# A change to a kernel

A Trainium2 kernel in raw Bass. Each change is traced through the code before it is run; then its result is given, and at the end why.

## The inputs

From the reference program:

~~~python
D_MODEL = 1024
BATCH = 1
SEQ = 256
DEPTH = 2
N_MIXERS = 2
N_RET_LAYERS = (DEPTH + 1) // 2
N_MLA_LAYERS = DEPTH // 2
ROPE_BASE = 10000.0
NORM_EPS = 1e-6
RET_HEADS = 4
RET_QK_DIM = D_MODEL // RET_HEADS
RET_V_DIM = 2 * RET_QK_DIM
RET_WIDTH = RET_HEADS * RET_V_DIM
RET_CHUNK = 128
MLA_HEADS = 16
MLA_NOPE = 128
MLA_ROPE = 64
MLA_V = 128
Q_LORA = 3 * D_MODEL // 4
KV_LORA = D_MODEL // 4
MLA_WIDTH = MLA_HEADS * MLA_V
Q_BLOCK = 128
PLE_DIM = 256
DEPTH_2 = 1
CONV_CH = D_MODEL // 2
CONV_K = 31
CONV_GROUPS = 8
POOL_CH = D_MODEL // 2
POOL_WINDOWS = (2, 4, 8, 16)
N_POOL_GROUPS = len(POOL_WINDOWS)
POOL_GROUP_CH = POOL_CH // N_POOL_GROUPS
POOL_GROUP_OUT = D_MODEL // N_POOL_GROUPS
N_BRANCH = 2
COL_A_VAL = CONV_CH
COL_A_GATE = 2 * CONV_CH
COL_POOL = 2 * CONV_CH + POOL_CH
COL_GATE_A = COL_POOL + D_MODEL
IN_COLS = COL_POOL + N_BRANCH * D_MODEL
D_FF = ((8 * D_MODEL // 3 + 127) // 128) * 128
FFN_K = 3
ALPHA = (2.0 * DEPTH_2) ** 0.25
LN_EPS = 1e-5
def setup_inputs(seed=0):
    out = dict(first_inputs(seed))
    for name, value in second_inputs(seed + 1).items():
        if name != "x":
            out[name + "_2"] = value
    return out
def setup_inputs(seed=0):
    import zlib
    import numpy as np
    out = dict(_drawn_inputs(seed))
    spreads = {}
    factors = {'post_norm_g': 2.781,
     'ret_gn_g': 3.234,
     'mla_q_norm_g': 5.723,
     'mla_kv_norm_g': 3.746,
     'b_ada_2': 8.0,
     'w_dw_a_2': 3.903,
     'b_dw_a_2': 8.0,
     'ln_a_g_2': 35.102,
     'ln_a_b_2': 64.0,
     'w_pw_a_2': 3.651,
     'pool_scale_2': 64.0,
     'ln1_b_2': 2.856,
     'b_dw_f_2': 27.409,
     'ln2_b_2': 2.832}
    for name, (base, spread) in spreads.items():
        noise = np.random.default_rng([zlib.crc32(name.encode()), seed]).standard_normal(out[name].shape)
        drawn = base * np.exp(spread * noise) if base else spread * noise
        out[name] = __import__('jax').numpy.asarray(drawn.astype(out[name].dtype))
    for name, factor in factors.items():
        out[name] = (out[name] * factor).astype(out[name].dtype)
    return out
~~~

## The kernel

This version passes the check below. Parts that the changes do not touch are left out, as marked.

~~~python
from contextlib import ExitStack
import numpy as np
import concourse.bass as bass
from concourse import mybir
F32 = mybir.dt.float32
F32R = mybir.dt.float32r
I32 = mybir.dt.int32
ALU = mybir.AluOpType
AX_X = mybir.AxisListType.X
ACT = mybir.ActivationFunctionType
P = 128
T = 256
D = 1024
DT = D // P
RING = 4
AHEAD = 3
RET_HEADS, RET_V = 4, 512
# ... lines 18 to 21 left out
FF_TILES = 22
# ... lines 23 to 36 left out
B_HEAD = 0
# ... lines 38 to 42 left out
B_GRP = B_MG + 2
B_MO = B_GRP + 46
B_PJ1 = B_MO + 16
B_PG1 = B_PJ1 + 2
B_WA = B_PG1 + 8
# ... lines 48 to 50 left out
B_PW = B_POOL + 1
B_WO = B_PW + 4
# ... lines 53 to 58 stand in the diff
A_WP = A_GRP + 24
A_WG = A_WP + 2
A_UP = A_WG + 8
V_HEAD = 0
V_KR = V_HEAD + 2 * RET_HEADS
V_WA = V_KR + 2
V_POOL = V_WA + 4
V_PW = V_POOL + 4
U_PRE0, U_PLE0, U_PRE1, U_QKV, U_PLE1, U_LNA, U_LNB = 0, 2, 4, 6, 8, 10, 12
K_RO, K_PG0, K_MIN, K_MO, K_PG1, K_WO, K_DN = 0, 1, 3, 5, 6, 8, 9
# ... lines 69 to 72 left out
def program(nc, x_in, p_in, pos_in, cols_in, rows_in, mask_in, tri_in, cnt_in, ident_in, swap_in, bias_in, ada_in, w, out):
    ctx = ExitStack()
    with ctx:
        def sb(name, shape, dt=F32):
            return ctx.enter_context(nc.sbuf_tensor(name, shape, dt))
        def sem(name):
            return ctx.enter_context(nc.semaphore(name))
        raw = sb("raw", [P, RING, 1024])
        whi = sb("whi", [P, RING, 1024], F32R)
        wlo = sb("wlo", [P, RING, 1024], F32R)
        ada_raw = sb("ada_raw", [P, 2, 1024])
        ada_acc = sb("ada_acc", [P, 2, 1024])
        X = sb("X", [P, 2, D])
        H = sb("H", [P, DT, 2, T], F32R)
        Y = sb("Y", [P, FF_TILES, 2, T], F32R)
        S = sb("S", [P, 4, 2, T], F32R)
# ... lines 89 to 91 left out
        Z = sb("Z", [P, DT, T])
        G = sb("G", [P, 16, T])
        praw = sb("praw", [P, 2, T])
        WK = sb("WK", [P, 20, T])
        TAB = sb("TAB", [P, 4, T])
# ... lines 97 to 107 left out
        SGT = sb("SGT", [P, 2, 512])
# ... lines 109 to 122 left out
        WT = flat(Z[:]).rearrange("p (t d) -> p t d", t=2)
        ROW_A, ROW_B, ROW_C, ROW_D = (flat(G[:, 4 * n:4 * n + 4, :]) for n in range(4))
        ROW_G1, ROW_G2 = flat(maskd[:]), flat(TAB[:])
        FIRST = (ROW_D, flat(WK[:, 0:4, :]))
        SQ = WK[:, 8:16, :]
# ... lines 128 to 134 left out
        KR = WK[:, 17, :]
        XQ = WK[:, 18:20, :]
        QN, KN = WK[:, 0:4, :], WK[:, 8:12, :]
        QR = WK[:, 12:14, :]
# ... lines 139 to 142 left out
        CI = WK[:, 0:5, :].rearrange("p a t -> p (a t)")[:, 0:4 * 286].rearrange("p (c n) -> p c n", c=4)
        CO = WK[:, 16:20, :]
        U = WK[:, 5:10, :].rearrange("p a t -> p (a t)")[:, 0:4 * 272].rearrange("p (c n) -> p c n", c=4)
# ... lines 146 to 155 left out
        PB = [ctx.enter_context(nc.psum_tensor(f"bank{i}", [P, 1024], F32)) for i in range(4)]
        bank = [PB[i // 2][:, 512 * (i % 2):512 * (i % 2) + 512] for i in range(8)]
        GA, GD = bank[0:2], bank[2:4]
        M0, M1, M2, M3 = bank[4:8]
        raw_loaded = [sem(f"raw_loaded{s}") for s in range(RING)]
# ... lines 161 to 166 stand in the diff
        in_x, in_x1, in_ident = sem("in_x"), sem("in_x1"), sem("in_ident")
# ... lines 168 to 176 left out
        dve_step, wt_ready, turned_psum, turn_hi, turn_lo = (sem("dve_step"), sem("wt_ready"), sem("turned_psum"),
                                                              sem("turn_hi"), sem("turn_lo"))
        shifted_a, shifted_d, g_psum, g_ready = sem("shifted_a"), sem("shifted_d"), sem("g_psum"), sem("g_ready")
        ln1_done, final = sem("ln1_done"), sem("final")
        rope_tmp, rope_ready = sem("rope_tmp"), sem("rope_ready")
        v_ready, at_ready, atm_ready = sem("v_ready"), sem("at_ready"), sem("atm_ready")
        o_ready, o_free = sem("o_ready"), sem("o_free")
        gsq, gstat, groot, grs = sem("gsq"), sem("gstat"), sem("groot"), sem("grs")
        yf_ready, yh_ready, y_ready = sem("yf_ready"), sem("yh_ready"), sem("y_ready")
# ... lines 186 to 188 left out
        sgt_ready = sem("sgt_ready")
# ... lines 190 to 194 left out
        t_psum, pt_ready, mo_psum, mo_gated = sem("t_psum"), sem("pt_ready"), sem("mo_psum"), sem("mo_gated")
# ... lines 196 to 205 left out
        def dcol(name, t):
            return cols[:, bass.ds(t + COLS[name], 1)] if not isinstance(t, int) else col(name, t)
        def pair(a, t):
# ... lines 209 to 214 stand in the diff
            return b[:, 512 * q:512 * q + 512].rearrange("p (k m) -> p k m", k=4)
        def over(a, n):
            return a.unsqueeze(1).to_broadcast([P, n, T])
        def f32(a):
            return a.bitcast(F32)
# ... lines 220 to 228 left out
        def _(sp):
            def load(base, src, n, per=0, i=0):
                s = base % RING
                sp.wait_ge(lo_done, base + 1 + per * i)
                sp.dma_start(raw[:, s, 0:n], src).then_inc(raw_loaded[s], 16)
            def load_loop(base, name, count, per, first=0):
                blocks, n = w[name], w[name].shape[2]
                with sp.Fori(0, count) as i:
                    for j in range(per):
                        load(base + j, blocks[bass.ds(per * i + first + j, 1)].rearrange("b p n -> p (b n)"), n, per, i)
            def load_some(base, name, j0, j1):
# ... lines 240 to 245 stand in the diff
                    load(base + j, w[name][j], 1024)
            def load_all(base, name):
                load_some(base, name, 0, w[name].shape[0])
            def load_first(n, g):
                sp.wait_ge(first_zero, n + 1)
                sp.dma_start(FIRST[n][0:1, :], bias_in[g].unsqueeze(0)).then_inc(first_row, 16)
            def load_row(dst, r, loaded):
                sp.dma_start(dst, rows_in[r].partition_broadcast(P)).then_inc(loaded, 16)
            sp.dma_start(X[:, 0, :], x_in[:, 0, :]).then_inc(in_x, 16)
            sp.dma_start(X[:, 1, :], x_in[:, 1, :]).then_inc(in_x1, 16)
# ... lines 256 to 262 stand in the diff
            load_some(B_RO, "ret_out", 1, 12)
            sp.wait_ge(y_ready, RET_HEADS)
            sp.wait_ge(trig_ready, 2)
# ... lines 266 to 293 left out
            sp.wait_ge(mo_gated, MLA_HEADS + 1)
            load_row(ROW_A, R_POST1, row_a)
            load_some(B_MO, "mla_out", 8, 16)
# ... lines 297 to 304 stand in the diff
            load_all(B_PW, "pw")
            load_some(B_WO, "mix", 0, 7)
            sp.wait_ge(merged_t, 4)
            load_row(ROW_A, R_LN1G, row_a)
# ... lines 309 to 315 stand in the diff
            load_all(B_DN, "down")
            finish(sp)
        @block.tensor
        def _(pe):
            mm = nc.tensor.matmul
            def products(base, parts, per=0, i=0, before=()):
                s = base % RING
                pe.wait_ge(lo_done, base + RING + 1 + per * i)
                for n, (t, a, o, start, stop) in enumerate(parts):
                    if n < len(before) and before[n]:
                        pe.wait_ge(*before[n])
                    c = slice(t * P, t * P + P)
                    mm(o, whi[:, s, c], a[:, 0, :], start=start, stop=False)
                    mm(o, whi[:, s, c], a[:, 1, :], start=False, stop=False)
                    last = mm(o, wlo[:, s, c], a[:, 0, :], start=False, stop=stop)
# ... lines 331 to 337 stand in the diff
                    c = slice(k * P, k * P + P)
                    last = mm(o[:, tok(t)], raw[:, s, c], WT[:, t, c], start=(k == 0), stop=(k == 7))
                if t == 1:
                    last.then_inc(pe_done, 1)
            def strip(base, o, a, per=0, i=0, before=()):
                products(base, [(k, a[:, k, :, :], o, k == 0, k == 7) for k in range(8)], per, i, before)
            def free_a(k, per=0, i=0):
                pe.wait_ge(act_free, k + 1 + per * i)
                return GA[k % 2]
            def free_d(k, per=0, i=0):
                pe.wait_ge(dve_free, k + 1 + per * i)
                return GD[k % 2]
            def halves(b):
                return b[:, 0:T], b[:, T:2 * T]
            def h_waits(u):
                return [(turn_lo, 2 * u + 3)] + [None] * 3 + [(turn_lo, 2 * u + 4)]
            def loaded(base):
                pe.wait_ge(lo_done, base + RING + 1)
            def row_products(base, o, t, a, k0, start, stop):
                s = base % RING
                for k in range(2):
                    c = slice(512 * k, 512 * k + 512)
                    mm(o, a[:, k0 + k, 0, tok(t)], whi[:, s, c], start=start and k == 0, stop=False)
                    mm(o, a[:, k0 + k, 0, tok(t)], wlo[:, s, c], start=False, stop=False)
                    last = mm(o, a[:, k0 + k, 1, tok(t)], whi[:, s, c], start=False, stop=stop and k == 1)
# ... lines 363 to 388 stand in the diff
            def turn_tile(u, t, src, b):
                pe.wait_ge(wt_ready, u + t + 1)
                for q in range(2):
                    for k in range(4):
                        last = nc.tensor.transpose(b[:, 512 * q + P * k:512 * q + P * k + P],
                                                   src[:, t, 512 * q + P * k:512 * q + P * k + P], ident[:])
                    last.then_inc(turned_psum, 1)
            def tile_waits(u, t):
                return [(turn_lo, 2 * (u + t) + 1), None, (turn_lo, 2 * (u + t) + 2)]
            def conv_mean(tiles):
                pe.wait_ge(g_ready, 2)
                for k in tiles:
# ... lines 401 to 404 left out
                    last = mm(M2[:, 0:T], ones[:], CO[:, k, :], start=(k == tiles[0]), stop=(k == tiles[-1]))
                last.then_inc(mean_psum, 1)
            def conv_squares():
                for k in range(4):
                    if k % 2 == 0:
                        pe.wait_ge(sq_ready, k // 2 + 1)
                    last = mm(M3[:, 0:T], ones[:], SQ[:, k, :], start=(k == 0), stop=(k == 3))
                last.then_inc(stat_ready, 1)
            def mod_columns(g, n, b):
                pe.wait_ge(ada_used, 2 + 8 * (g + n))
                for a in range(n):
                    for t in range(8):
                        x = 8 * a + t
                        last = mm(b[:, x:x + P], ada_acc[:, a, t * P:t * P + P], ones[:], start=True, stop=True)
                last.then_inc(mod_psum, 1)
            def sum_row(ops, b):
                pe.wait_ge(ada_used, 2 + ops)
                for h in range(2):
# ... lines 423 to 433 stand in the diff
                    loaded(base + h)
                    row_products(base + h, half(0, 0, h), 0, S, 0, True, True)
                    row_products(base + h, half(0, 1, h), 1, S, 0, True, True).then_inc(pe_done, 1)
            def gate_rows(base, u, h):
                token_pass(base, 0, h, H, 0, 4, tile_waits(u, 0))
                token_pass(base, 1, h, H, 0, 4, tile_waits(u, 1))
            def strips_a(base, a, count, v=None):
                with pe.Fori(0, count) as i:
                    for j in range(4):
                        if j % 2 == 0:
                            b = free_a(a + j // 2, 2, i)
                        strip(base + j, halves(b)[j % 2], H, 4, i, h_waits(v) if v is not None and j == 0 else ())
            def strips_d(base, d, count, v):
                with pe.Fori(0, count) as i:
                    for j in range(4):
                        if j % 2 == 0:
# ... lines 450 to 456 stand in the diff
                          stop=True)
            last.then_inc(row_spread, 1)
            hold(PB[1], 3)
# ... lines 460 to 473 stand in the diff
                        kk = 2 * j + k
                        c = slice(512 * k, 512 * k + 512)
                        for t, o in ((0, M0), (1, M1)):
                            tt = slice(P * t, P * t + P)
                            mm(o, Hh[:, kk, tt], whi[:, s, c], start=(kk == 0), stop=False)
# ... lines 479 to 496 stand in the diff
                    mm(o, V[:, 0, c], AT[:, 0:T], start=True, stop=False)
# ... lines 498 to 510 stand in the diff
            out_product(B_RO, 0)
# ... lines 512 to 517 left out
            gate_rows(B_PG0, U_PLE0, 1)
# ... lines 519 to 528 stand in the diff
            strip(B_MIN + 9, halves(b)[1], H)
            turn_tile(U_QKV, 1, WT, PB[3])
# ... lines 531 to 534 left out
            pe.wait_ge(dve_free, V_WA + 2)
# ... lines 536 to 624 left out
                values(3)
# ... lines 626 to 633 stand in the diff
            projection(B_PJ1, 1)
            turn_tile(U_PLE1, 1, X, PB[3])
            gate_rows(B_PG1, U_PLE1, 0)
            gate_rows(B_PG1, U_PLE1, 1)
            turn_tile(U_LNA, 0, WT, PB[0])
# ... lines 639 to 652 stand in the diff
                    pe.wait_ge(dve_free, V_WA + 4 + 2)
# ... lines 654 to 713 left out
        def _(act):
            activation = nc.scalar.activation
            def split(base, n=1024, per=0, i=0):
                b = base + AHEAD
# ... lines 718 to 726 stand in the diff
                for n in range(2):
                    act.wait_ge(ada_used, x + n + 1 + per * i)
# ... lines 729 to 750 left out
            def hi_quad(u, t, q, b, parts=((0, 4),), dst=None):
                act.wait_ge(turned_psum, 2 * (u + t) + q + 1)
                for k, n in parts:
                    o = (H[:, 4 * q + k:4 * q + k + n, 0, tok(t)] if dst is None else dst[k])
                    op = activation(o, quad(b, q)[:, k:k + n, :], ACT.Copy)
                op.then_inc(turn_hi, 1)
# ... lines 757 to 763 left out
            def part_hi(t, q, done, n):
                zt = WT[:, t, :].rearrange("p (k m) -> p k m", k=8)
                act.wait_ge(done, n)
                activation(H[:, 4 * q:4 * q + 4, 0, tok(t)], zt[:, 4 * q:4 * q + 4, :], ACT.Copy).then_inc(turn_hi, 1)
            def skip_split(n):
                activation(warm[:, 15:16], ones[:, 0:1], ACT.Copy).then_inc(hi_done, n)
            def dyn(a, t, n):
# ... lines 771 to 776 stand in the diff
                    if j == 6:
                        table(ACT.Sqrt)
                    if j == 10:
                        used(base + 7)
                        square_half(0, 0)
                        first_half(0)
                        square_half(1, 0)
                        first_half(1)
                    if j == 13:
                        act.wait_ge(tok_done, k + 1)
                        square_half(0, 1)
                        root_of_halves(n + 1, 0)
                    if base != B_RO or j > 1:
                        split(base + j)
                    if j % 4 == 0:
                        load_ada(ada0 + j // 2, 0, 0)
                used(base + 15)
                square_half(1, 1)
                root_of_halves(n + 2, 1)
# ... lines 796 to 803 left out
            def gate_evac(bj, bg, u, k, x0, squares):
# ... lines 805 to 826 left out
                if squares:
# ... lines 828 to 836 stand in the diff
                act.wait_ge(in_p, 16 * layer + 16)
                activation(Sh[:, 0:2, :], praw[:], ACT.Copy).then_inc(ph_ready, 1)
# ... lines 839 to 841 left out
            act.dma_start(ROW_A[0:1, :], rows_in[R_PRE0].unsqueeze(0)).then_inc(row_a, 16)
# ... lines 843 to 845 left out
            for t in range(2):
                act.wait_ge((in_x, in_x1)[t], 16)
# ... lines 848 to 873 stand in the diff
                        split(B_HEAD + j, 1024, 12, i)
                    if j in (1, 6):
                        load_ada(0 if j == 1 else 2, 4, i)
                    if j == 8:
                        used(B_HEAD + 7, 12, i)
                        activation(V[:, 0, :], M0, ACT.Copy).then_inc(v_ready, 1)
                        activation(V[:, 1, :], M1, ACT.Copy).then_inc(v_ready, 1)
# ... lines 881 to 885 left out
                    if j == 11:
                        act.wait_ge(gstat, i + 1)
                        activation(root[:], M1[:, 0:T], ACT.Sqrt, bias=col("rms_eps"), scale=1.0 / RET_V).then_inc(groot, 1)
                evac(B_HEAD + 11, 1, SG[:, 2:4, :], ACT.Silu, 12, i)
                act.wait_ge(yf_ready, i + 1)
                activation(dyn(Yh, 4 * i, 4), YF, ACT.Copy).then_inc(yh_ready, 1)
                split(B_HEAD + 12, 1024, 12, i)
# ... lines 893 to 898 stand in the diff
                hi_quad(U_PRE1, 0, q, PB[0])
# ... lines 900 to 933 left out
            def group(o, i, gates):
# ... lines 935 to 986 left out
                act.wait_ge(mo_gated, at(5, 4))
                activation(dyn(Yh, 4 * i + 4 * o, 4), YG, ACT.Copy).then_inc(yh_ready, 1)
            with act.Fori(0, 3) as i:
                group(0, i, 4)
            group(3, 0, 2)
            out_rows(B_MO, K_MO, 40, 2)
            gate_evac(B_PJ1, B_PG1, U_PLE1, K_PG1, X_PLE1, False)
            act.wait_ge(mod_one, 2)
            shift_part(U_LNA, 0, 0, PB[0], 8, 0)
            shift_part(U_LNA, 0, 1, PB[0], 8, 0)
# ... lines 997 to 999 left out
            part_hi(1, 0, shifted_a, 3)
# ... lines 1001 to 1016 stand in the diff
                if per or k > 3:
# ... lines 1018 to 1082 left out
            var_root(6, 1)
            shift_part(U_LNB, 1, 0, PB[3], 32, 24)
# ... lines 1085 to 1092 stand in the diff
            def hidden_hi(n, k):
                act.wait_ge(f_ready, n)
                activation(dyn(Yh, k, 2), FF, ACT.Copy).then_inc(fh_ready, 1)
            def up_pass(o, i):
                def conv_start(f):
# ... lines 1098 to 1100 left out
                        activation(CV[:, 2 * f + n, :], GA[f][:, T * n:T * n + T], ACT.Identity,
                                   bias=dcol("bdwf", x), scale=dcol("dwf", x + 2 * 44)).then_inc(cv0, 1)
# ... lines 1103 to 1112 stand in the diff
                split(B_UP + 4 * o + 4, 1024, 4, i)
# ... lines 1114 to 1128 left out
        def _(dve):
# ... lines 1130 to 1132 left out
            def split(base, n=1024, per=0, i=0):
                b = base + AHEAD
                if b >= B_END:
# ... lines 1136 to 1142 stand in the diff
                return a[:, bass.ds(t, n), :]
            zeros = [1]
            def ada(x, n, a, per, i, o=0, before=None):
                dve.wait_ge(ada_loaded[n], 16 * (x // 2) + 16 + 16 * (per // 2) * i)
                dve.wait_ge(ada_used, x + 2 + per * i)
# ... lines 1148 to 1185 left out
            def lo_tile(u, t, b):
                for q in range(2):
                    lo_quad(u, t, q, b)
# ... lines 1189 to 1210 left out
            def skip_split(n):
                nc.vector.memset(prime[:, 0:1], 0.0).then_inc(lo_done, n)
            def shifted_lo(u, t):
                zt = WT[:, t, :].rearrange("p (k m) -> p k m", k=8)
                for q in range(2):
# ... lines 1216 to 1224 stand in the diff
                for j in range(13):
                    if base != B_RO or j > 1:
                        split(base + j)
                    if j == 1:
                        dve.wait_ge(first_row, 16 if base == B_RO else 32)
                    if j % 4 == 1:
                        ada(ada0 + j // 2, 0, 0, 0, 0, j // 4, FIRST[base != B_RO] if j == 1 else None)
                    if j % 4 == 2:
                        ada(ada0 + j // 2, 1, 0, 0, 0, j // 4)
                    if j == 12:
                        ada(ada0 + 6, 0, 0, 0, 0, 3)
                dve.wait_ge(row_a, loaded)
                post_rows(n_root, 0, row)
                split(base + 13)
                split(base + 14)
                ada(ada0 + 7, 1, 0, 0, 0, 3)
# ... lines 1241 to 1248 stand in the diff
                update(0, 0, 0, x0)
# ... lines 1250 to 1266 left out
            def p_lo(layer):
                dve.wait_ge(ph_ready, layer + 1)
                tt(S[:, 0:2, 1, :], praw[:], f32(S[:, 0:2, 0, :]), ALU.subtract).then_inc(p_ready, 1)
# ... lines 1270 to 1276 left out
            nc.vector.memset(prime[:, 7:8], 0.0).then_inc(mo_gated, 1)
# ... lines 1278 to 1282 left out
            dve.wait_ge(row_spread, 1)
# ... lines 1284 to 1293 stand in the diff
            dve.wait_ge(in_pos, 16)
# ... lines 1295 to 1306 left out
            for c in TURN:
# ... lines 1308 to 1314 stand in the diff
            with dve.Fori(0, RET_HEADS) as i:
# ... lines 1316 to 1347 left out
                dve.wait_ge(groot, i + 2)
                nc.vector.reciprocal(rstd[:], root[:]).then_inc(grs, 1)
                dve.wait_ge(grs, i + 1)
                dve.wait_ge(o_free, i + 2)
                tt(YF, YF, over(rstd[:], 4), ALU.mult).then_inc(yf_ready, 1)
                dve.wait_ge(yh_ready, i + 1)
                tt(dyn(Yl, 4 * i, 4), YF, f32(dyn(Yh, 4 * i, 4)), ALU.subtract).then_inc(y_ready, 1)
# ... lines 1355 to 1360 stand in the diff
            root_of(1)
# ... lines 1362 to 1484 left out
            update(3, 1, 1, X_PLE1)
# ... lines 1486 to 1493 stand in the diff
            shifted_lo(U_LNA, 0)
# ... lines 1495 to 1510 stand in the diff
                    x = CI[:, c, bass.ds(k + per * i, T)]
# ... lines 1512 to 1596 left out
            residual_half(0, 1, ROW_G1)
# ... lines 1598 to 1606 stand in the diff
            shifted_lo(U_LNB, 0)
# ... lines 1608 to 1759 left out
def _wide(a):
    return np.concatenate([_rows(a[:, 0:512]), _rows(a[:, 512:1024])])
def _col(a):
    return a.reshape(-1, P).T
def kernel(x, p, positions, pre_norm_g, post_norm_g, ret_w_in, ret_gn_g, ret_w_out, mla_w_in, mla_q_norm_g,
# ... lines 1765 to 1789 left out
    up = _strips(w_up_2[0])
    order = [x for t in range(FF_TILES) for x in (t, FF_TILES + t)]
    weights = {
        "head": cat(heads), "ret_out": _wide(ret_w_out[0]), "proj0": _wide(ple_w_proj[0]),
# ... lines 1794 to 1800 stand in the diff
        "pw": _short(w_pw_a_2[0], 2), "mix": _wide(w_out_2[0]), "up": up[order],
# ... lines 1802 to 1838 left out
~~~

## The check

Each version is built for the chip and then run in the instruction-level simulator with its race detector on. The run must end, and the outputs must be finite and agree with the reference within bounds. A version can fail by a data race, a semaphore race, a deadlock, NaN or inf, wrong values, a read of memory that it has not written, or a refusal by the build. The simulator fills memory that was never written with NaN and refuses most reads of bytes that still belong to an earlier tile.

## Change 1, to the kernel above

~~~diff
--- before.py
+++ after.py
@@ -53,6 +53,11 @@
 B_UP = B_WO + 8
 B_DN = B_UP + 2 * FF_TILES
 B_END = B_DN + FF_TILES
+SPARE = {B_HEAD + 4: 0, B_WA + 4: 0, B_WA + 5: 1, B_UP + 4: 0, B_UP + 5: 1}
+def raw_count(b):
+    return 16 * (b // RING + 1 - sum(x % RING == b % RING and x <= b for x in SPARE))
+def spare_count(b):
+    return 16 * sum(SPARE[x] == SPARE[b] and x <= b for x in SPARE)
 A_HEAD = 0
 A_MG = A_HEAD + 2 * RET_HEADS
 A_GRP = A_MG + 2
@@ -161,6 +166,8 @@
         lo_done, hi_done, pe_done = sem("lo_done"), sem("hi_done"), sem("pe_done")
         act_free, dve_free = sem("act_free"), sem("dve_free")
         ada_loaded = [sem(f"ada_loaded{s}") for s in range(2)]
+        plain_a, plain_d = sem("plain_a"), sem("plain_d")
+        spare_loaded = [sem(f"spare_loaded{s}") for s in range(2)]
         ada_used, mod_psum, mod_done = sem("ada_used"), sem("mod_psum"), sem("mod_done")
         ada_zero, first_zero, first_row = sem("ada_zero"), sem("first_zero"), sem("first_row")
         in_cols, in_pos, in_const, in_p = sem("in_cols"), sem("in_pos"), sem("in_const"), sem("in_p")
@@ -209,6 +216,8 @@
             return a[:, 2 * t:2 * t + 2, :]
         def wide(b):
             return b.rearrange("p (a t) -> p a t", a=2)
+        def block_in(b, n):
+            return ada_raw[:, SPARE[b], 0:n] if b in SPARE else raw[:, b % RING, 0:n]
         def tok(t):
             return slice(P * t, P * t + P)
         def quad(b, q):
@@ -240,6 +249,8 @@
                 blocks, n = w[name], w[name].shape[2]
                 for j in range(j0, j1):
                     load(base + j, blocks[j], n)
+            def load_spare(b, src):
+                sp.dma_start(ada_raw[:, SPARE[b], :], src).then_inc(spare_loaded[SPARE[b]], 16)
             def load_plain(base, name, j0, j1):
                 for j in range(j0, j1):
                     sp.wait_ge(pe_done, base + j + 1)
@@ -256,7 +267,10 @@
             load_some(B_HEAD, "head", 0, 2)
             sp.dma_start(cols[:], cols_in).then_inc(in_cols, 16)
             sp.dma_start(posi, pos_in.partition_broadcast(P)).then_inc(in_pos, 16)
-            load_some(B_HEAD, "head", 2, 12)
+            load_some(B_HEAD, "head", 2, 4)
+            load_spare(B_HEAD + 4, w["head"][4])
+            load_plain(B_HEAD, "head", 5, 6)
+            load_some(B_HEAD, "head", 6, 12)
             load_loop(B_HEAD + 12, "head", RET_HEADS - 1, 12, 12)
             load_some(B_RO, "ret_out", 0, 1)
             load_first(0, 2)
@@ -297,8 +311,11 @@
             load_all(B_PJ1, "proj1")
             load_loop(B_PG1, "ple_gate1", 2, 4)
             load_some(B_WA, "conv_in", 0, 4)
-            load_plain(B_WA, "conv_in", 4, 6)
-            load_some(B_WA, "conv_in", 6, 8)
+            sp.wait_ge(ada_used, 2 + 48)
+            load_spare(B_WA + 4, w["conv_in"][4])
+            load_spare(B_WA + 5, w["conv_in"][5])
+            load_plain(B_WA, "conv_in", 6, 7)
+            load_some(B_WA, "conv_in", 7, 8)
             load_all(B_WP, "pool_in")
             load_loop(B_WG, "gates", 4, 4)
             load_all(B_POOL, "pool_w")
@@ -309,7 +326,10 @@
             load_row(ROW_B, R_LN1B, row_b)
             load_some(B_WO, "mix", 7, 8)
             load_some(B_UP, "up", 0, 4)
-            load_plain(B_UP, "up", 4, 8)
+            sp.wait_ge(lo_done, RING + B_WA + 6)
+            load_spare(B_UP + 4, w["up"][4])
+            load_spare(B_UP + 5, w["up"][5])
+            load_plain(B_UP, "up", 6, 8)
             load_loop(B_UP + 8, "up", 9, 4, 8)
             load_row(ROW_C, R_LN2G, row_c)
             load_row(ROW_D, R_LN2B, row_d)
@@ -331,7 +351,7 @@
                 last.then_inc(pe_done, 1)
             def plain_strip(base, o, t, before=()):
                 s = base % RING
-                pe.wait_ge(raw_loaded[s], 16 * (base // RING) + 16)
+                pe.wait_ge(raw_loaded[s], raw_count(base))
                 for k in range(8):
                     if k < len(before) and before[k]:
                         pe.wait_ge(*before[k])
@@ -363,26 +383,26 @@
                 return last
             def half(n, t, h):
                 return PB[n + t][:, 512 * h:512 * h + 512]
-            def token_pass(base, t, h, a, j0, n, before=()):
+            def token_pass(base, t, h, a, j0, n, before=(), flip=0):
                 for j in range(j0, n):
                     b = base + n * h + j
                     if t == 0:
                         loaded(b)
                     if j < len(before) and before[j]:
                         pe.wait_ge(*before[j])
-                    last = row_products(b, half(2, t, h), t, a, 2 * j, j == 0, j == n - 1)
+                    last = row_products(b, half(2, t, h ^ flip), t, a, 2 * j, j == 0, j == n - 1)
                     if t == 1:
                         last.then_inc(pe_done, 1)
                 if t == 0:
                     last.then_inc(tok_done, 1)
-            def both_tokens(base, h, a, n, j1, before=()):
+            def both_tokens(base, h, a, n, j1, before=(), flip=0):
                 for j in range(j1):
                     b = base + n * h + j
                     loaded(b)
                     if j < len(before) and before[j]:
                         pe.wait_ge(*before[j])
-                    row_products(b, half(2, 0, h), 0, a, 2 * j, j == 0, j == n - 1)
-                    row_products(b, half(2, 1, h), 1, a, 2 * j, j == 0, j == n - 1).then_inc(pe_done, 1)
+                    row_products(b, half(2, 0, h ^ flip), 0, a, 2 * j, j == 0, j == n - 1)
+                    row_products(b, half(2, 1, h ^ flip), 1, a, 2 * j, j == 0, j == n - 1).then_inc(pe_done, 1)
             def hold(b, n):
                 for _ in range(n):
                     mm(b[:, 0:P], ones[:], ones[:], start=True, stop=True)
@@ -423,11 +443,13 @@
                     c = slice(512 * h, 512 * h + 512)
                     last = mm(b[:, c], ones[:], ada_acc[:, 0, c], start=True, stop=True)
                 last.then_inc(g_psum, 1)
-            def out_product(base, y0):
-                both_tokens(base, 0, Y, 8, 8, [(y_ready, y0 + j // 2 + 1) if j % 2 == 0 else None for j in range(8)])
-                both_tokens(base, 1, Y, 8, 4)
-                token_pass(base, 0, 1, Y, 4, 8)
-                token_pass(base, 1, 1, Y, 4, 8)
+            def out_product(base, y0, flip=0, free=None):
+                both_tokens(base, 0, Y, 8, 8, [(y_ready, y0 + j // 2 + 1) if j % 2 == 0 else None for j in range(8)], flip)
+                if free is not None:
+                    pe.wait_ge(*free)
+                both_tokens(base, 1, Y, 8, 4, (), flip)
+                token_pass(base, 0, 1, Y, 4, 8, (), flip)
+                token_pass(base, 1, 1, Y, 4, 8, (), flip)
             def projection(base, layer):
                 pe.wait_ge(p_ready, layer + 1)
                 for h in range(2):
@@ -450,7 +472,7 @@
                             b = free_d(d + j // 2, 2, i)
                         strip(base + j, halves(b)[j % 2], H, 4, i, h_waits(v) if j == 0 else ())
             pe.wait_ge(const_ready, 1)
-            hold(PB[1], 8)
+            hold(PB[1], 4)
             pe.wait_ge(row_a, 16)
             for h in range(2):
                 last = mm(PB[0][:, 512 * h:512 * h + 512], ones[0:1, :], ROW_A[0:1, 512 * h:512 * h + 512], start=True,
@@ -460,14 +482,23 @@
             pe.wait_ge(in_ident, 16)
             turn_tile(U_PRE0, 0, WT, PB[2])
             turn_tile(U_PRE0, 1, WT, PB[3])
-            with pe.Fori(0, RET_HEADS) as i:
+            first = halves(free_d(V_HEAD))
+            plain_strip(B_HEAD, first[0], 0, [(plain_a, 1)] + [None] * 3 + [(plain_d, 1)])
+            plain_strip(B_HEAD + 1, first[1], 0)
+            plain_strip(B_HEAD, first[0], 1, [(plain_a, 2)] + [None] * 3 + [(plain_d, 2)])
+            plain_strip(B_HEAD + 1, first[1], 1)
+            b = free_d(V_HEAD + 1)
+            strip(B_HEAD + 2, halves(b)[0], H, before=h_waits(U_PRE0))
+            strip(B_HEAD + 3, halves(b)[1], H)
+            def head_strips(n0, i):
                 for j in range(4):
                     if j % 2 == 0:
-                        b = free_d(V_HEAD + j // 2, 2, i)
-                    strip(B_HEAD + j, halves(b)[j % 2], H, 12, i, h_waits(U_PRE0) if j == 0 else ())
-                pe.wait_ge(groot, i + 1)
+                        b = free_d(V_HEAD + 2 * n0 + j // 2, 2, i)
+                    strip(B_HEAD + 12 * n0 + j, halves(b)[j % 2], H, 12, i)
+            def head_rest(n0, i):
+                pe.wait_ge(groot, i + n0 + 1)
                 for j in range(4):
-                    base = B_HEAD + 4 + j
+                    base = B_HEAD + 12 * n0 + 4 + j
                     s = base % RING
                     pe.wait_ge(lo_done, base + RING + 1 + 12 * i)
                     for k in range(2):
@@ -479,18 +510,18 @@
                             mm(o, Hh[:, kk, tt], wlo[:, s, c], start=False, stop=False)
                             last = mm(o, Hl[:, kk, tt], whi[:, s, c], start=False, stop=(kk == 7))
                     last.then_inc(pe_done, 1)
-                pe.wait_ge(rope_ready, 4 * i + 4)
-                pe.wait_ge(o_free, i + 1)
+                pe.wait_ge(rope_ready, 4 * i + 4 * n0 + 4)
+                pe.wait_ge(o_free, i + n0 + 1)
                 for d in range(2):
                     mm(M2[:, 0:T], K[:, d, 0:P], Q[:, d, :], start=(d == 0), stop=(d == 1))
                 for d in range(2):
                     last = mm(M2[:, T:T + P], K[:, d, P:T], Q[:, d, P:T], start=(d == 0), stop=(d == 1))
                 last.then_inc(at_ready, 1)
-                b = free_a(A_HEAD, 2, i)
-                strip(B_HEAD + 8, halves(b)[0], H, 12, i)
-                strip(B_HEAD + 9, halves(b)[1], H, 12, i)
-                pe.wait_ge(v_ready, 2 * i + 2)
-                pe.wait_ge(atm_ready, 2 * i + 2)
+                b = free_a(A_HEAD + 2 * n0, 2, i)
+                strip(B_HEAD + 12 * n0 + 8, halves(b)[0], H, 12, i)
+                strip(B_HEAD + 12 * n0 + 9, halves(b)[1], H, 12, i)
+                pe.wait_ge(v_ready, 2 * i + 2 * n0 + 2)
+                pe.wait_ge(atm_ready, 2 * i + 2 * n0 + 2)
                 for t in range(4):
                     o = (M3, M2)[t // 2][:, T * (t % 2):T * (t % 2) + T]
                     c = slice(P * t, P * t + P)
@@ -498,13 +529,17 @@
                     last = mm(o[:, P:T], V[:, 1, c], AT[:, T:T + P], start=False, stop=True)
                     if t % 2 == 1:
                         last.then_inc(o_ready, 1)
-                b = free_a(A_HEAD + 1, 2, i)
-                strip(B_HEAD + 10, halves(b)[0], H, 12, i)
-                pe.wait_ge(gsq, 2 * i + 2)
+                b = free_a(A_HEAD + 2 * n0 + 1, 2, i)
+                strip(B_HEAD + 12 * n0 + 10, halves(b)[0], H, 12, i)
+                pe.wait_ge(gsq, 2 * i + 2 * n0 + 2)
                 for t in range(4):
                     last = mm(M1[:, 0:T], ones[:], SQ[:, t, :], start=(t == 0), stop=(t == 3))
                 last.then_inc(gstat, 1)
-                strip(B_HEAD + 11, halves(b)[1], H, 12, i)
+                strip(B_HEAD + 12 * n0 + 11, halves(b)[1], H, 12, i)
+            head_rest(0, 0)
+            with pe.Fori(0, RET_HEADS - 1) as i:
+                head_strips(1, i)
+                head_rest(1, i)
             mod_columns(0, 2, GD[1])
             pe.wait_ge(o_free, RET_HEADS + 1)
             pe.wait_ge(groot, RET_HEADS + 1)
@@ -519,10 +554,10 @@
             turn_tile(U_PRE1, 0, WT, PB[0])
             token_pass(B_MIN, 0, 0, H, 0, 4, tile_waits(U_PRE1, 0))
             turn_tile(U_PRE1, 1, WT, PB[1])
+            sum_row(24, PB[0])
             token_pass(B_MIN, 1, 0, H, 0, 4, tile_waits(U_PRE1, 1))
             token_pass(B_MIN, 0, 1, H, 0, 4)
             token_pass(B_MIN, 1, 1, H, 0, 4)
-            sum_row(24, PB[0])
             b = free_d(V_KR)
             strip(B_MIN + 8, halves(b)[0], H)
             turn_tile(U_QKV, 0, WT, PB[2])
@@ -626,8 +661,7 @@
             with pe.Fori(0, 3) as i:
                 group(0, i, 4)
             group(3, 0, 2)
-            pe.wait_ge(mo_gated, 4 * 4 + 1)
-            out_product(B_MO, RET_HEADS)
+            out_product(B_MO, RET_HEADS, 1, (mo_gated, 4 * 4 + 1))
             turn_tile(U_PLE1, 0, X, PB[2])
             pe.wait_ge(act_free, A_WP + 2)
             pe.wait_ge(mod_done, 2)
@@ -639,14 +673,19 @@
             sum_row(48, PB[2])
             first = halves(free_d(V_WA))
             plain_strip(B_WA, first[0], 0, [(shifted_a, 1)] + [None] * 3 + [(shifted_a, 2)])
+            plain_strip(B_WA + 1, first[1], 0)
             turn_tile(U_LNA, 1, WT, PB[3])
-            plain_strip(B_WA + 1, first[1], 0)
+            third = halves(free_d(V_WA + 1))[0]
+            plain_strip(B_WA + 2, third, 0)
             plain_strip(B_WA, first[0], 1, [(shifted_a, 3)] + [None] * 3 + [(shifted_d, 1)])
             plain_strip(B_WA + 1, first[1], 1)
-            for j in range(2, 8):
+            plain_strip(B_WA + 2, third, 1)
+            for j in range(3, 8):
                 if j % 2 == 0:
                     b = free_d(V_WA + j // 2)
-                strip(B_WA + j, halves(b)[j % 2], H, before=h_waits(U_LNA) if j == 2 else ())
+                else:
+                    b = GD[j // 2 % 2]
+                strip(B_WA + j, halves(b)[j % 2], H, before=h_waits(U_LNA) if j == 3 else ())
             pe.wait_ge(g_ready, 2)
             def tap(k, i=0, per=0):
                 if k == 0:
@@ -718,9 +757,12 @@
                 if b >= B_END:
                     return
                 s = b % RING
-                act.wait_ge(raw_loaded[s], 16 * (b // RING) + 16 + 16 * (per // RING) * i)
+                if b in SPARE:
+                    act.wait_ge(spare_loaded[SPARE[b]], spare_count(b))
+                else:
+                    act.wait_ge(raw_loaded[s], raw_count(b) + 16 * (per // RING) * i)
                 act.wait_ge(pe_done, b + 1 + per * i)
-                activation(whi[:, s, 0:n], raw[:, s, 0:n], ACT.Copy).then_inc(hi_done, 1)
+                activation(whi[:, s, 0:n], block_in(b, n), ACT.Copy).then_inc(hi_done, 1)
             def used(base, per=0, i=0):
                 act.wait_ge(pe_done, base + RING + 1 + per * i)
             def load_ada(x, per, i):
@@ -771,6 +813,7 @@
                 return a[:, bass.ds(t, n), :]
             def out_rows(base, k, ada0, n):
                 def square_half(t, h):
+                    h ^= base == B_MO
                     c = slice(512 * h, 512 * h + 512)
                     square_sum(PB[2 + t][:, c], WT[:, t, c], ssq[:, t, h:h + 1])
                 for j in range(16):
@@ -828,9 +871,9 @@
                     split(bg + 5)
                     square_x(0, 1, x0 + 3)
                     split(bg + 6)
+                    split(bg + 7)
                 else:
-                    skip_split(2)
-                split(bg + 7)
+                    skip_split(3)
                 used(bg + 7)
                 sigmoid(3, 1, 1, x0)
             def p_hi(layer):
@@ -848,26 +891,29 @@
                 square_sum(X[:, t, :], WT[:, t, :], ssq[:, t, 0:1])
                 act.wait_ge(row_sq, t + 1)
                 row_root_of(t, ssq[:, t, 0:1], D, eps[:, 0:1])
+            def plain_quad(t, b):
+                act.wait_ge(turned_psum, 2 * t + 1)
+                activation(WT[:, t, 0:512], b[:, 0:512], ACT.Copy).then_inc(plain_a, 1)
+            plain_quad(0, PB[2])
+            plain_quad(1, PB[3])
+            for t in range(2):
+                for q in range(2):
+                    hi_quad(U_PRE0, t, q, PB[2 + t])
+            skip_split(2)
+            split(-1)
+            split(B_HEAD)
             act.dma_start(maskd[:], mask_in).then_inc(in_const, 16)
             act.dma_start(tri[:], tri_in).then_inc(in_const, 16)
             act.dma_start(cnt[:], cnt_in).then_inc(in_const, 16)
             act.dma_start(swap[:], swap_in).then_inc(in_const, 16)
             act.dma_start(praw[:], p_in[0]).then_inc(in_p, 16)
-            for q in range(2):
-                hi_quad(U_PRE0, 0, q, PB[2])
-            split(-3)
-            for q in range(2):
-                hi_quad(U_PRE0, 1, q, PB[3])
-            split(-2)
-            split(-1)
-            split(B_HEAD)
-            p_hi(0)
             act.wait_ge(in_cols, 16)
             activation(siluc[:], col("c", 0, 8), ACT.Silu).then_inc(silu_c, 1)
             table(ACT.Sin)
             split(B_HEAD + 1)
             act.wait_ge(trig_arg, 1)
             activation(TAB[:, 0:2, :], rt, ACT.Sin).then_inc(trig_ready, 1)
+            act.wait_ge(lo_done, RING + B_HEAD + 5)
             with act.Fori(0, RET_HEADS) as i:
                 for j in range(1, 12):
                     if j > 1:
@@ -893,6 +939,7 @@
                 split(B_HEAD + 13, 1024, 12, i)
             act.wait_ge(mla_arg, 1)
             activation(TAB[:, 2:4, :], mt, ACT.Sin).then_inc(trig_ready, 1)
+            p_hi(0)
             out_rows(B_RO, K_RO, 16, 0)
             gate_evac(B_PJ0, B_PG0, U_PLE0, K_PG0, X_PLE0, True)
             for q in range(2):
@@ -1001,16 +1048,22 @@
             part_hi(1, 1, shifted_d, 1)
             act.wait_ge(g_psum, 2)
             activation(ROW_G2, PB[2][:], ACT.Copy).then_inc(g_ready, 1)
-            with act.Fori(0, 2) as i:
-                def value_gate(f, i):
-                    act.wait_ge(dve_free, V_WA + 2 + 2 * i)
-                    used(B_WA + 2 * f + 1, 4, i)
-                    activation(SGT[:, f, 0:T], GD[f][:, T:2 * T], ACT.Sigmoid).then_inc(sgt_ready, 1)
-                for j in range(4):
-                    split(B_WA + j, 1024, 4, i)
-                    if j == 2:
-                        value_gate(0, i)
-                value_gate(1, i)
+            def value_gate(n):
+                act.wait_ge(dve_free, V_WA + 2 + n // 2 * 2)
+                used(B_WA + 2 * n + 1)
+                activation(SGT[:, n % 2, 0:T], GD[n % 2][:, T:2 * T], ACT.Sigmoid).then_inc(sgt_ready, 1)
+            split(B_WA)
+            value_gate(0)
+            split(B_WA + 1)
+            split(B_WA + 2)
+            value_gate(1)
+            split(B_WA + 3)
+            split(B_WA + 4)
+            split(B_WA + 5)
+            value_gate(2)
+            split(B_WA + 6)
+            split(B_WA + 7)
+            value_gate(3)
             act.wait_ge(pads, 1)
             act.wait_ge(in_ident, 16)
             def tap(k, i=0, per=0):
@@ -1085,8 +1138,8 @@
             part_hi(1, 0, shifted_a, 6)
             part_hi(1, 1, shifted_d, 2)
             skip_split(4)
+            split(B_UP + 1)
             act.wait_ge(pads, 2)
-            split(B_UP + 1)
             def gelu(n):
                 act.wait_ge(cv_step, 8 * n)
                 activation(GG, CV.rearrange("p (f n) t -> p f n t", n=2)[:, :, 1, :], ACT.Gelu_apprx_tanh).then_inc(gg_ready, 1)
@@ -1103,10 +1156,11 @@
                     activation(UPAD[:, 2 * f:2 * f + 2, 2:2 + T], wide(GA[f]), ACT.Copy).then_inc(act_free, 1)
                 if o:
                     gelu(i + o)
-                split(B_UP + 4 * o + 2, 1024, 4, i)
-                if o:
+                    split(B_UP + 4 * o + 2, 1024, 4, i)
                     act.wait_ge(f_ready, i + o)
                 conv_start(0)
+                if not o:
+                    split(B_UP + 2)
                 split(B_UP + 4 * o + 3, 1024, 4, i)
                 if o:
                     hidden_hi(i + o, 2 * i + 2 * o - 2)
@@ -1136,7 +1190,7 @@
                     return
                 s = b % RING
                 dve.wait_ge(hi_done, b + 1 + per * i)
-                tt(wlo[:, s, 0:n], raw[:, s, 0:n], f32(whi[:, s, 0:n]), ALU.subtract).then_inc(lo_done, 1)
+                tt(wlo[:, s, 0:n], block_in(b, n), f32(whi[:, s, 0:n]), ALU.subtract).then_inc(lo_done, 1)
             def used(base, per=0, i=0):
                 dve.wait_ge(pe_done, base + RING + 1 + per * i)
             def dyn(a, t, n):
@@ -1216,9 +1270,14 @@
                     c = slice(4 * q, 4 * q + 4)
                     dve.wait_ge(turn_hi, 2 * (u + t) + q + 1)
                     tt(H[:, c, 1, tok(t)], zt[:, c, :], f32(H[:, c, 0, tok(t)]), ALU.subtract).then_inc(turn_lo, 1)
-            def residual_half(t, h, row):
+            def gated_half(t, h, row):
                 c = slice(512 * h, 512 * h + 512)
                 step(tt(WT[:, t, c], PB[2 + t][:, c], row[:, c], ALU.mult))
+            def residual_half(t, h, row):
+                gated_half(t, h, row)
+                added_half(t, h)
+            def added_half(t, h):
+                c = slice(512 * h, 512 * h + 512)
                 step(stt(X[:, t, c], X[:, t, c], ALPHA, WT[:, t, c], ALU.mult, ALU.add))
                 half_stats(t, h)
             def out_rows(base, ada0, n_root, row, loaded):
@@ -1241,8 +1300,8 @@
                 split(base + 15)
                 post_rows(n_root + 1, 1, row)
             def gate_start(bj, bg, u, x0, stats):
+                lo_tile(u, 0, PB[2])
                 split(bj)
-                lo_tile(u, 0, PB[2])
                 split(bj + 1)
                 split(bg)
                 lo_tile(u, 1, PB[3])
@@ -1284,10 +1343,12 @@
             for t in range(2):
                 inverse_of(t + 1, t)
                 pre_rows(t, PB[0][:])
+            for t in range(2):
+                dve.wait_ge(turned_psum, 2 * t + 2)
+                nc.vector.tensor_copy(WT[:, t, 512:1024], PB[2 + t][:, 512:1024]).then_inc(plain_d, 1)
             lo_tile(U_PRE0, 0, PB[2])
-            split(-3)
             lo_tile(U_PRE0, 1, PB[3])
-            split(-2)
+            skip_split(2)
             split(-1)
             split(B_HEAD)
             dve.wait_ge(in_cols, 16)
@@ -1308,7 +1369,6 @@
                 chained(stt(rt, rk, -c, rt, ALU.mult, ALU.add))
             chained(ts(rt[:, 0, :], rt[:, 0, :], float(np.float32(np.pi / 2)), None, ALU.add))
             ts(rt, rt, PI_IN, -PI_IN, ALU.min, ALU.max).then_inc(trig_arg, 1)
-            p_lo(0)
             dve.wait_ge(trig_ready, 1)
             dve.wait_ge(in_const, 16 * 4)
             dve.wait_ge(silu_c, 1)
@@ -1355,6 +1415,7 @@
                 split(B_HEAD + 12, 1024, 12, i)
                 split(B_HEAD + 13, 1024, 12, i)
             mod_read(0, 0, 2, GD[1])
+            p_lo(0)
             out_rows(B_RO, 16, 3, ROW_A, 32)
             gate_start(B_PJ0, B_PG0, U_PLE0, X_PLE0, False)
             dve.wait_ge(row_b, 16)
@@ -1486,8 +1547,7 @@
             dve.wait_ge(x_ready, X_PLE1 + 4)
             half_stats(1, 1)
             variance(1)
-            skip_split(2)
-            split(B_PG1 + 7)
+            skip_split(3)
             dve.wait_ge(mod_one, 2)
             centred_rows(6, 1)
             shift_quad(U_LNA, 1, PB[3], 8, 0)
@@ -1495,16 +1555,22 @@
             shifted_lo(U_LNA, 1)
             nc.vector.memset(CI[:, :, 0:30], 0.0).then_inc(ci_pad, 1)
             dve.wait_ge(ci_pad, 1)
-            with dve.Fori(0, 2) as i:
-                def gated_value(f, i):
-                    dve.wait_ge(sgt_ready, 2 * i + f + 1)
-                    tt(CI[:, bass.ds(2 * i + f, 1), 30:30 + T], GD[f][:, 0:T].unsqueeze(1), SGT[:, f:f + 1, 0:T],
-                       ALU.mult).then_inc(dve_free, 1)
-                for j in range(4):
-                    split(B_WA + j, 1024, 4, i)
-                    if j == 2:
-                        gated_value(0, i)
-                gated_value(1, i)
+            def gated_value(n):
+                dve.wait_ge(sgt_ready, n + 1)
+                tt(CI[:, n:n + 1, 30:30 + T], GD[n % 2][:, 0:T].unsqueeze(1), SGT[:, n % 2:n % 2 + 1, 0:T],
+                   ALU.mult).then_inc(dve_free, 1)
+            split(B_WA)
+            gated_value(0)
+            split(B_WA + 1)
+            split(B_WA + 2)
+            gated_value(1)
+            split(B_WA + 3)
+            split(B_WA + 4)
+            split(B_WA + 5)
+            gated_value(2)
+            split(B_WA + 6)
+            split(B_WA + 7)
+            gated_value(3)
             dve.wait_ge(dve_free, V_WA + 4 + 2)
             def taps(k, i=0, per=0):
                 for c in range(3):
@@ -1598,9 +1664,10 @@
             dve.wait_ge(row_a, 64)
             dve.wait_ge(row_b, 32)
             first_norm(7, 0)
+            used(B_WO + 7)
+            gated_half(1, 1, ROW_G1)
             centred_rows(8, 0, True)
-            used(B_WO + 7)
-            residual_half(1, 1, ROW_G1)
+            added_half(1, 1)
             first_norm(9, 1)
             centred_rows(10, 1, True)
             shift_quad(U_LNB, 1, PB[3], 32, 24)
@@ -1794,7 +1861,7 @@
         "ple_gate0": _wide(ple_w_gate[0]), "mla_qkv": _wide(mi[:, 0:1024]), "mla_kr": _strips(kr),
         "mla_gate": _strips(mi[:, 1088:]), "uk": _short(uk, 4),
         "uv": cat([_rows(uv[:, 512 * g:512 * g + 512]) for g in range(4)]), "uq": cat(uqs),
-        "mla_out": _wide(mla_w_out[0]), "proj1": _wide(ple_w_proj[1]), "ple_gate1": _wide(ple_w_gate[1]),
+        "mla_out": _wide(np.roll(mla_w_out[0], 512, axis=1)), "proj1": _wide(ple_w_proj[1]), "ple_gate1": _wide(ple_w_gate[1]),
         "conv_in": np.stack([av, ag], axis=1).reshape(8, P, 1024), "pool_in": _strips(w2[:, 1024:1536]),
         "gates": _strips(w2[:, 1536:]),
         "pool_w": w_pool_2[0].reshape(4, P, 2, P).transpose(1, 0, 2, 3).reshape(1, P, 1024),
~~~

### Trace

1. Hunks in order.
 - `SPARE`, `raw_count`, `spare_count`: five weight blocks move from the `raw` ring to `ada_raw` slots 0/1. New semaphores are `plain_a`, `plain_d`, `spare_loaded`.
 - sp queue: head 4, conv_in 4–5 and up 4–5 go to spare; head 5 and conv_in 6 become plain loads, and up 6–7 stay plain loads.
 - PE: `flip` for the MLA out product, with a later `mo_gated` wait. Head 0 is peeled, using plain fp32 strips for blocks 0–1. `sum_row(24)` moves earlier. conv_in has a third plain strip.
 - ACT/DVE: `plain_quad` and copies into `WT`, `skip_split` counts, `p_hi(0)`/`p_lo(0)` later, value gates unrolled, `gated_half` earlier, `lo_tile` before `split(bj)`.
 - Host: `mla_out` columns rolled by 512.

2. Head counters. `lo_done` and `pe_done` start at RING=4, since block b is ready at b+5. `skip_split(2)` gives 6, `split(-1)` handles block 2 (7), `split(B_HEAD)` block 3 (8), `split(B_HEAD + 1)` block 4 (9). ACT's `act.wait_ge(lo_done, RING + B_HEAD + 5)` is 9, so block 4 has left `ada_raw` slot 0 before the loop's first `load_ada` overwrites it. No slot clash there.

3. Raw ring at the head. Block 5 (slot 1) waits `pe_done` ≥ 6, which is block 1 finished by PE. Block 6 waits `lo_done` ≥ 7, block 2. Could block 8 overwrite slot 0 while PE still reads block 0? It waits `lo_done` ≥ 9, block 4; block 4's hi needs `pe_done` ≥ 5, block 0 done. Count: `raw_count(8)` = 16·(3−1) = 32, matching loads 0 and 8. On trip i=1, b=20 needs 32+48 = 80, five loads; correct. ACT's loop covers b=5..16 statically, and none of these is a `SPARE` key. The DVE loop head is left out; twelve blocks per trip imply the same range.

4. Plain strips of head 0. `plain_quad(0)` writes `WT[:, 0, 0:512]` after `turned_psum` ≥ 1, when the four transposes reading those columns are complete. The DVE copy writes 512:1024 after ≥ 2. For tile 1 the numbers are 3 and 4. PE waits `(plain_a, 1)` at k=0, `(plain_d, 1)` at k=4, then 2 and 2. All bytes are written before being read. `first[0]` and `first[1]` share bank 2, but each group of eight ends before the next `start`, so cleared bits harm nothing.

5. Banks 4–7 at that point: does DVE's copy of bank 5 meet ACT's `hi_quad` of bank 5? The Trainium skill's PSUM page says two engines reading one bank and quadrant collide. Copy 0 starts straight after `pre_rows(1)`. ACT must first wait `turned_psum` ≥ 3, which needs tile 1's transposes after that same `pre_rows(1)`, then run `plain_quad(1)` and quad (0,0). No semaphore orders the two reads, but four fp32 transposes and two ACT ops lie between; copy 1 has four ACT ops as distance. They are reads, so no value race; a small risk stays.

6. Reuse by V: `head_rest(0, 0)` writes M0/M1 after block 2's strip waited on `turn_lo` 3 and 4, so the transposed data has been consumed. `groot` i+n0+1, `rope_ready` 4i+4n0+4, `free_d(2·n0+…)` and `free_a` match the old sequences with head 0 peeled. Whether trig scratch `rt` shares `WT` stands in left-out lines.

7. conv_in. With block counts as the names give them, B_WA=158. Blocks 162/163 load after `ada_used` ≥ 50, when all 48 ada reads are over. `spare_count(162)`=32 and `spare_count(163)`=16, correct. Block 164 waits for plain block 160. Block 166 waits `lo_done` ≥ 167, block 162, whose hi needed 158 done. Skips are 3 on both engines, for 158–160.

8. Value gates, all four trips.
 - n=0: `used(B_WA + 1)`, bank 2, while PE writes bank 3.
 - n=1: `used(B_WA + 3)`; block 161's lo comes from `split(B_WA)` ahead of it.
 - PE's j=4 waits `dve_free` V_WA+3, met by `gated_value(0)`; j=6 needs `gated_value(1)`.
 - n=2 and 3 wait V_WA+4, so `SGT` slots are free.
 - Splits: 166 needs block 162, 167 needs 163, 168 needs 164, each with its lo issued earlier. The chain has no cycle.

9. Up. Spares 203/204 load after `lo_done` RING+B_WA+6, block 163 read by DVE. Counts 48 and 32. Block 207 waits `lo_done` ≥ 208, block 203, hence 199 is finished. Only `split(B_UP + 1)` and the o=0 splits name the spare keys; o=1 starts past them. `conv_start(0)` before `split(B_UP + 2)` needs only GA data that PE already produced.

10. `sum_row(24, PB[0])`: tile 0 of U_PRE1 sits in PB[0]. The preceding `token_pass(B_MIN, 0, 0, ...)` waits both `turn_lo` marks of that tile, so PB[0] has been read. `ada_used` ≥ 26 comes from B_RO's rows.

11. Flip. Rolling by 512 makes the first eight blocks the original right half; h=0 goes to `half(2, t, 1)`, columns 512:1024, the right place. Banks 4 and 6 are written only after `(mo_gated, 17)`. Whether banks 5 and 7 are idle earlier is in left-out group code. `square_half` flips both slice and `ssq` column, so it reads the completed half. `first_half` is left out; if it reads `ssq` column 0 rather than a total, it would take a stale sum there. Open, not provable.

12. Remaining moves. `gated_half(1, 1)` writes `WT[:, 1, 512:]`, while `centred_rows(8, 0)` concerns tile 0; `added_half` reads it later behind `step`. `used(B_WO + 7)` now stands before tile 0's centring; PE needs no more than split weights for that, unless left-out PE lines turn tile 0 first. `lo_tile` before `split(bj)`: PE's projection uses blocks split earlier, no cycle. `p_lo` follows `ph_ready`, and `projection` waits `p_ready`.

13. Weighing: every printed count and buffer handover closes. The riskiest new access is the spare block in `ada_raw`, closed by `act.wait_ge(lo_done, RING + B_HEAD + 5)` and `sp.wait_ge(ada_used, 2 + 48)`. The remaining doubt is `first_half` with the flipped `ssq` column, which would give wrong values. The forecast is that it passes.

Verdict before the run: it passes the check (chance of passing: 62 in 100).

### Result

The version failed with a data race.

~~~text
PsumBankConflict: PSUM bank conflict (core 0): Activation READ(bank2) and the earlier DVE READ(bank2) both use PSUM bank 5, partitions 0-31, and nothing orders them: the earlier instruction is DVE instruction #17 and engine Activation is only synchronized with DVE instructions through #16.
Prior Instruction I-5875 : DVE TensorCopy wait:S[turned_psum]>=2 out=[dt.float32@Z_set+512:[[2048, 128], [1, 512]]] in=[dt.float32@bank2_set+512:[[1024, 128], [1, 512]]]  update:S[plain_d]++1
Current Instruction I-4566 : ACT Activation wait:S[turned_psum]>=2 out=[dt.float32r@H_set+2048:[[4096, 128], [512, 4], [1, 128]]] in=[dt.float32@bank2_set+512:[[1024, 128], [1, 512]], 0, 1, 0] func=ActivationFunctionType.Copy  update:S[turn_hi]++1
~~~

## Trying a fix

Step 5 found this fault. DVE #17, the `tensor_copy` from `bank2_set+512` that adds to `plain_d`, is copy 0; the Activation read adding to `turn_hi` is `hi_quad(U_PRE0, 0, 1, PB[2])`. Each waits `turned_psum` >= 2. The same slip stands for tile 1 in bank 7.

~~~diff
--- before.py
+++ after.py
@@ -899,4 +899,6 @@
             for t in range(2):
                 for q in range(2):
+                    if q == 1:
+                        act.wait_ge(plain_d, t + 1)
                     hi_quad(U_PRE0, t, q, PB[2 + t])
             skip_split(2)
~~~

`plain_d` reaches 1 and 2 when the reads of banks 5 and 7 finish, so each second ACT quad follows its DVE copy. Both copies need only `turned_psum`, whose transposes need `pre_rows` before them, so no cycle forms and no count changes. `lo_quad` already follows `turn_hi`. What remains is a second fault behind this early one: `first_half` with the flip, scratch sharing `WT`, and left-out uses of banks 5 and 7. Chance of passing: 72 in 100.

The patched version gave wrong values.

~~~text
output 0 (1, 256, 1024): relative error 1.155e-01 (under 2e-2 is asked for); farthest at (0, 232, 114): -4.39122200012207 for -5.598231792449951
~~~

### A second try, on top of the first

The run shows the bank conflict gone and a fault that it hid now showing; the message names output 0 but no instruction. Step 11 left this point open. With `flip`, the half finished first is columns 512:1024. `h ^= base == B_MO` sends `square_half(t, 0)` there, but also moves its sum from `ssq` column 0 to column 1. `first_half(t)` follows at once, before `square_half(t, 1)` fills column 0. Likely, since its body is left out, it reads column 0, last written by an earlier norm, and `root_of_halves` adds column 1. The root then mixes an old sum with one half of the new squares. The slice must flip while the `ssq` column keeps the order of finishing; mending `square_half` restores that for both readers without touching left-out lines.

~~~diff
--- before.py
+++ after.py
@@ -814,6 +814,6 @@
             def out_rows(base, k, ada0, n):
                 def square_half(t, h):
-                    h ^= base == B_MO
-                    c = slice(512 * h, 512 * h + 512)
+                    side = h ^ (base == B_MO)
+                    c = slice(512 * side, 512 * side + 512)
                     square_sum(PB[2 + t][:, c], WT[:, t, c], ssq[:, t, h:h + 1])
                 for j in range(16):
~~~

Column 0 again holds the sum of whichever half finished first and column 1 the other, so `first_half` and `root_of_halves` meet the columns in the order they had before the flip. The PSUM and `WT` slices stay flipped with the product, and no semaphore count changes. The printed ring and spare counts still close. The risk is that `first_half` reads something else, or that the wrong values come from another moved line. Chance of passing: 82 in 100.

The patched version passed the check.

The run confirms both repairs together: the `plain_d` waits order the reads of banks 5 and 7, and the unflipped `ssq` column gives right values (not run on a chip). The patch cures both faults. It gives up the overlap of ACT's second quads with DVE's copies; of the change, only the flip of the `ssq` column is taken back. That `first_half` reads column 0, that `root_of_halves` adds column 1, and that `lo_quad` follows `turn_hi`, were guesses at left-out lines; none was shown directly.

## Why change 1 failed

Two engines' reads of one PSUM bank and quadrant need an order just as a read and a write do; the Trainium skill's PSUM page says so. Before the change, DVE's first printed read of these banks was `lo_tile`, whose `turn_hi` wait followed ACT's read (inferred from `shifted_lo`; its quad body is left out).

The second fault has its own rule: a partial sum must be stored where its reader looks at that moment, even if the data it sums has moved. The run bears this out, as naming the `ssq` column by order of finishing was the only edit between wrong values and a pass.

On a chip the PSUM page measured colliding ScalarE and VectorE reads as an error with wrong data, so overlap would do harm. The four transposes and two ACT instructions between them may keep the reads apart; nothing guarantees it (not run).

The trace in hindsight. Step 5 found the exact pair, stated the rule and wrote "No semaphore orders the two reads", then closed with "They are reads, so no value race; a small risk stays". It took distance in time for an order and two reads for harmless. The PSUM page it cited includes reads against reads and reports wrong data from them. ACT's printed waits before these quads contain no `plain_d`, and the transposes that meet its `turned_psum` waits come before PE's own waits on `plain_d`, so no chain leads there either; together this was enough to forecast this failure before the run. Step 13's "every printed count and buffer handover closes" contradicts step 5.

Step 11 also found the second fault and called it "Open, not provable". The runs settle it: with the bank conflict cured the flipped `ssq` column gave wrong values, and the patched version, which flips only the slice, passed. Keeping the column in order of finishing leaves each reader with the same columns at the same times as in the passing version. The printed calls put `first_half(t)` before `square_half(t, 1)`, the call that now fills column 0, which made the doubt a serious one. Step 13 named it as the remaining doubt and still forecast a pass.

To carry over. When a change adds a second engine's read of a PSUM bank and quadrant, look for a semaphore wait, or a chain of them, that orders it against the other engine's accesses there; intervening instructions alone are not an order, and two reads can collide as well. When a change swaps the order in which halves finish, check that each partial result still lands where its first reader looks.
